# Expert weights laid out in 128-row tiles on the host; token-row selection and hidden transpose read contiguous columns

A Trainium2 kernel in raw Bass, reviewed for correctness before it was run.

## The reference

~~~python
import math
import jax, jax.numpy as jnp
from jax import lax
import numpy as np
D_MODEL = 1024
BATCH = 1
SEQ = 512
DEPTH = 2
HEAD_DIM = 64
MIX_WIDTH = D_MODEL
HG_WIDTH = MIX_WIDTH // 4
S5_WIDTH = MIX_WIDTH // 4
ATTN_WIDTH = MIX_WIDTH - HG_WIDTH - S5_WIDTH
HG_HEADS = HG_WIDTH // HEAD_DIM
HG_CHUNK = 16
ATTN_HEADS = ATTN_WIDTH // HEAD_DIM
KV_HEADS = 2
KV_WIDTH = KV_HEADS * HEAD_DIM
Q_BLOCK = 128
ROPE_THETA = 10000.0
GRID_W = 64
S5_CH_PER_GROUP = 16
S5_GROUPS = S5_WIDTH // S5_CH_PER_GROUP
S5_STATE = 64
N_EXPERT_GROUPS = 4
EXPERTS_PER_GROUP = 8
N_EXPERTS = N_EXPERT_GROUPS * EXPERTS_PER_GROUP
TOP_K_IN_GROUP = 2
EXPERT_FF = D_MODEL // 2
MOE_BLOCK = 128
NORM_EPS = 1e-6
IN_SPLITS = (HG_WIDTH, HG_WIDTH, HG_WIDTH, HG_WIDTH, HG_WIDTH, ATTN_WIDTH, KV_WIDTH, KV_WIDTH, S5_WIDTH)
IN_WIDTH = sum(IN_SPLITS)
IN_OFFSETS = tuple(sum(IN_SPLITS[:i + 1]) for i in range(len(IN_SPLITS) - 1))
kernel_name = "hybrid_hgrn2_gqa_s5_hmoe_encoder"
def rms_norm(x, g):
    xf = x.astype(jnp.float32)
    y = xf * lax.rsqrt(jnp.mean(xf * xf, axis=-1, keepdims=True) + NORM_EPS)
    return (y * g.astype(jnp.float32)).astype(x.dtype)
def split_heads(t, n_heads):
    B, S, _ = t.shape
    return t.reshape(B, S, n_heads, -1).transpose(0, 2, 1, 3)
def gla_chunkwise(q, k, v, log_f):
    B, H, S, dk = q.shape
    dv = v.shape[-1]
    n_chunks = S // HG_CHUNK
    rs = lambda t: t.reshape(B, H, n_chunks, HG_CHUNK, t.shape[-1])
    q, k, v, log_f = rs(q), rs(k), rs(v), rs(log_f)
    b = jnp.cumsum(log_f, axis=3)
    b_last = b[:, :, :, -1:, :]
    q_dec = q * jnp.exp(b)
    k_dec = k * jnp.exp(-b)
    scores = jnp.einsum('bhntd,bhnsd->bhnts', q_dec, k_dec)
    mask = jnp.tril(jnp.ones((HG_CHUNK, HG_CHUNK), dtype=bool))
    scores = jnp.where(mask, scores, 0.0)
    o_intra = jnp.einsum('bhnts,bhnsv->bhntv', scores, v)
    k_end = k * jnp.exp(b_last - b)
    chunk_kv = jnp.einsum('bhntd,bhntv->bhndv', k_end, v)
    chunk_decay = jnp.exp(b_last[:, :, :, 0, :])
    def step(state, inp):
        dec, kv = inp
        return dec[..., None] * state + kv, state
    _, s_start = lax.scan(step, jnp.zeros((B, H, dk, dv), jnp.float32),
                          (jnp.moveaxis(chunk_decay, 2, 0), jnp.moveaxis(chunk_kv, 2, 0)))
    s_start = jnp.moveaxis(s_start, 0, 2)
    o_inter = jnp.einsum('bhntd,bhndv->bhntv', q_dec, s_start)
    return (o_intra + o_inter).reshape(B, H, S, dv)
def hgrn2_mixer(q, i, g, zf, zb, lb, norm_g):
    B, S, _ = q.shape
    qh = split_heads(jax.nn.silu(q.astype(jnp.float32)), HG_HEADS)
    vh = split_heads(i.astype(jnp.float32), HG_HEADS)
    def log_forget(z, lbd):
        return jnp.logaddexp(jnp.log1p(-lbd) + jax.nn.log_sigmoid(z.astype(jnp.float32)), jnp.log(lbd))
    lf_f = split_heads(log_forget(zf, lb[0]), HG_HEADS)
    lf_b = split_heads(log_forget(zb, lb[1]), HG_HEADS)
    flip = lambda t: jnp.flip(t, axis=2)
    o_f = gla_chunkwise(qh, -jnp.expm1(lf_f), vh, lf_f)
    o_b = flip(gla_chunkwise(flip(qh), flip(-jnp.expm1(lf_b)), flip(vh), flip(lf_b)))
    o = (o_f + o_b).transpose(0, 2, 1, 3)
    gate = jax.nn.silu(g.astype(jnp.float32)).reshape(B, S, HG_HEADS, HEAD_DIM)
    o = rms_norm(o, norm_g) * gate
    return o.reshape(B, S, HG_WIDTH).astype(q.dtype)
def axial_rope_tables(S):
    rows_count = S // GRID_W
    rows = jnp.repeat(jnp.arange(rows_count, dtype=jnp.float32), GRID_W)
    cols = jnp.tile(jnp.arange(GRID_W, dtype=jnp.float32), rows_count)
    pairs = HEAD_DIM // 4
    freqs = jnp.power(jnp.float32(ROPE_THETA), -jnp.arange(pairs, dtype=jnp.float32) / pairs)
    ang = jnp.concatenate([rows[:, None] * freqs, cols[:, None] * freqs], axis=-1)
    return jnp.cos(ang), jnp.sin(ang)
def apply_rope(x, cos, sin):
    xf = x.astype(jnp.float32).reshape(*x.shape[:-1], HEAD_DIM // 2, 2)
    x0, x1 = xf[..., 0], xf[..., 1]
    c, s = cos[None, :, None, :], sin[None, :, None, :]
    return jnp.stack([x0 * c - x1 * s, x0 * s + x1 * c], axis=-1).reshape(x.shape)
def gqa_attention(q, k, v, q_gain, k_gain, cos, sin):
    B, S, _ = q.shape
    G = ATTN_HEADS // KV_HEADS
    qh = apply_rope(rms_norm(q.reshape(B, S, ATTN_HEADS, HEAD_DIM), q_gain), cos, sin)
    kh = apply_rope(rms_norm(k.reshape(B, S, KV_HEADS, HEAD_DIM), k_gain), cos, sin).transpose(0, 2, 1, 3)
    vh = v.reshape(B, S, KV_HEADS, HEAD_DIM).astype(jnp.float32).transpose(0, 2, 1, 3)
    n_blocks = S // Q_BLOCK
    qb = qh.reshape(B, n_blocks, Q_BLOCK, KV_HEADS, G, HEAD_DIM).transpose(1, 0, 3, 4, 2, 5)
    scale = HEAD_DIM ** -0.5
    def attend(q_blk):
        s = jnp.einsum('bkgqd,bksd->bkgqs', q_blk, kh) * scale
        p = jax.nn.softmax(s, axis=-1)
        return jnp.einsum('bkgqs,bksd->bkgqd', p, vh)
    o = lax.map(attend, qb)
    return o.transpose(1, 0, 4, 2, 3, 5).reshape(B, S, ATTN_WIDTH).astype(q.dtype)
def _linear_combine(left, right):
    a_l, b_l = left
    a_r, b_r = right
    return a_r * a_l, a_r * b_l + b_r
def s5_mixer(u, a_re, a_im, log_dt, b_re, b_im, c_re, c_im, d_skip, w_glu, b_glu):
    B, S, _ = u.shape
    uf = u.astype(jnp.float32)
    ug = uf.reshape(B, S, S5_GROUPS, S5_CH_PER_GROUP).astype(jnp.complex64)
    y = d_skip.astype(jnp.float32) * uf
    for d in range(2):
        lam = lax.complex(a_re[d].astype(jnp.float32), a_im[d].astype(jnp.float32))
        dt = jnp.exp(log_dt[d].astype(jnp.float32))[:, None]
        lam_bar = jnp.exp(lam * dt)
        b_mat = lax.complex(b_re[d].astype(jnp.float32), b_im[d].astype(jnp.float32))
        b_bar = ((lam_bar - 1.0) / lam)[..., None] * b_mat
        bu = jnp.einsum('bsgc,gpc->sbgp', ug, b_bar)
        a = jnp.broadcast_to(lam_bar[None, None], (S, 1, S5_GROUPS, S5_STATE))
        _, states = lax.associative_scan(_linear_combine, (a, bu), axis=0, reverse=(d == 1))
        c_mat = lax.complex(c_re[d].astype(jnp.float32), c_im[d].astype(jnp.float32))
        y = y + jnp.real(jnp.einsum('sbgp,gcp->bsgc', states, c_mat)).reshape(B, S, S5_WIDTH)
    z = jax.nn.gelu(y)
    out = z * jax.nn.sigmoid(z @ w_glu.astype(jnp.float32) + b_glu.astype(jnp.float32))
    return out.astype(u.dtype)
def hier_moe(h, w_rg, b_rg, w_re, b_re, w_gate, w_up, w_down):
    B, S, D = h.shape
    T = B * S
    hf = h.reshape(T, D)
    tok = jnp.arange(T, dtype=jnp.int32)
    g_logits = (hf @ w_rg + b_rg).astype(jnp.float32)
    g_prob = jax.nn.softmax(g_logits, axis=-1)
    g_sel = jnp.argmax(g_logits, axis=-1).astype(jnp.int32)
    p_group = g_prob[tok, g_sel]
    e_logits = (hf @ w_re + b_re).astype(jnp.float32).reshape(T, N_EXPERT_GROUPS, EXPERTS_PER_GROUP)
    top_val, top_idx = lax.top_k(e_logits[tok, g_sel], TOP_K_IN_GROUP)
    gate = p_group[:, None] * jax.nn.softmax(top_val, axis=-1)
    expert_id = g_sel[:, None] * EXPERTS_PER_GROUP + top_idx.astype(jnp.int32)
    n_assign = T * TOP_K_IN_GROUP
    flat_e = expert_id.reshape(n_assign)
    flat_w = gate.reshape(n_assign)
    flat_tok = jnp.repeat(tok, TOP_K_IN_GROUP)
    order = jnp.argsort(flat_e)
    sorted_e, sorted_tok, sorted_w = flat_e[order], flat_tok[order], flat_w[order]
    counts = jnp.bincount(flat_e, length=N_EXPERTS)
    padded = ((counts + MOE_BLOCK - 1) // MOE_BLOCK) * MOE_BLOCK
    starts = jnp.cumsum(counts) - counts
    pends = jnp.cumsum(padded)
    pstarts = pends - padded
    dest = pstarts[sorted_e] + (jnp.arange(n_assign, dtype=jnp.int32) - starts[sorted_e])
    n_blocks = -(-n_assign // MOE_BLOCK) + N_EXPERTS
    n_rows = n_blocks * MOE_BLOCK
    buf_tok = jnp.full((n_rows,), T, jnp.int32).at[dest].set(sorted_tok)
    buf_w = jnp.zeros((n_rows,), jnp.float32).at[dest].set(sorted_w)
    blk_e = jnp.minimum(jnp.searchsorted(pends, jnp.arange(n_blocks, dtype=jnp.int32) * MOE_BLOCK, side='right'),
                        N_EXPERTS - 1)
    x_pad = jnp.concatenate([hf, jnp.zeros((1, D), hf.dtype)], axis=0)
    def expert_block(args):
        rows, e = args
        xb = x_pad[rows]
        return (jax.nn.silu(xb @ w_gate[e]) * (xb @ w_up[e])) @ w_down[e]
    ys = lax.map(expert_block, (buf_tok.reshape(n_blocks, MOE_BLOCK), blk_e))
    ys = ys.reshape(n_rows, D) * buf_w[:, None].astype(ys.dtype)
    out = jax.ops.segment_sum(ys, buf_tok, num_segments=T + 1)[:T]
    return out.reshape(B, S, D)
def setup_inputs(seed: int = 0) -> dict:
    key = jax.random.key(seed)
    ks = jax.random.split(key, 32)
    f32 = jnp.float32
    nrm = lambda k, shape, scale: scale * jax.random.normal(k, shape, f32)
    L = DEPTH
    return {
        "x": nrm(ks[0], (BATCH, SEQ, D_MODEL), 1.0),
        "norm1_g": 1.0 + nrm(ks[1], (L, D_MODEL), 0.02),
        "w_in": nrm(ks[2], (L, D_MODEL, IN_WIDTH), D_MODEL ** -0.5),
        "hgrn_lower_bounds": nrm(ks[3], (L, 2, HG_WIDTH), 0.5),
        "hgrn_norm_g": 1.0 + nrm(ks[4], (L, HEAD_DIM), 0.02),
        "attn_q_norm_g": 1.0 + nrm(ks[5], (L, HEAD_DIM), 0.02),
        "attn_k_norm_g": 1.0 + nrm(ks[6], (L, HEAD_DIM), 0.02),
        "s5_a_re": -0.5 + nrm(ks[7], (L, 2, S5_GROUPS, S5_STATE), 0.01),
        "s5_a_im": jnp.pi * jnp.arange(S5_STATE, dtype=f32) + nrm(ks[8], (L, 2, S5_GROUPS, S5_STATE), 0.01),
        "s5_log_dt": jax.random.uniform(ks[9], (L, 2, S5_GROUPS), f32, math.log(1e-3), math.log(1e-1)),
        "s5_b_re": nrm(ks[10], (L, 2, S5_GROUPS, S5_STATE, S5_CH_PER_GROUP), (2 * S5_CH_PER_GROUP) ** -0.5),
        "s5_b_im": nrm(ks[11], (L, 2, S5_GROUPS, S5_STATE, S5_CH_PER_GROUP), (2 * S5_CH_PER_GROUP) ** -0.5),
        "s5_c_re": nrm(ks[12], (L, 2, S5_GROUPS, S5_CH_PER_GROUP, S5_STATE), 0.5),
        "s5_c_im": nrm(ks[13], (L, 2, S5_GROUPS, S5_CH_PER_GROUP, S5_STATE), 0.5),
        "s5_d": nrm(ks[14], (L, S5_WIDTH), 1.0),
        "s5_w_glu": nrm(ks[15], (L, S5_WIDTH, S5_WIDTH), S5_WIDTH ** -0.5),
        "s5_b_glu": nrm(ks[16], (L, S5_WIDTH), 0.01),
        "w_out": nrm(ks[17], (L, MIX_WIDTH, D_MODEL), MIX_WIDTH ** -0.5),
        "norm2_g": 1.0 + nrm(ks[18], (L, D_MODEL), 0.02),
        "router_group_w": nrm(ks[19], (L, D_MODEL, N_EXPERT_GROUPS), D_MODEL ** -0.5),
        "router_group_b": nrm(ks[20], (L, N_EXPERT_GROUPS), 0.01),
        "router_expert_w": nrm(ks[21], (L, D_MODEL, N_EXPERTS), D_MODEL ** -0.5),
        "router_expert_b": nrm(ks[22], (L, N_EXPERTS), 0.01),
        "expert_w_gate": nrm(ks[23], (L, N_EXPERTS, D_MODEL, EXPERT_FF), D_MODEL ** -0.5),
        "expert_w_up": nrm(ks[24], (L, N_EXPERTS, D_MODEL, EXPERT_FF), D_MODEL ** -0.5),
        "expert_w_down": nrm(ks[25], (L, N_EXPERTS, EXPERT_FF, D_MODEL), EXPERT_FF ** -0.5),
        "final_norm_g": 1.0 + nrm(ks[26], (D_MODEL,), 0.02),
    }
def reference(x, norm1_g, w_in, hgrn_lower_bounds, hgrn_norm_g, attn_q_norm_g, attn_k_norm_g,
              s5_a_re, s5_a_im, s5_log_dt, s5_b_re, s5_b_im, s5_c_re, s5_c_im, s5_d, s5_w_glu, s5_b_glu,
              w_out, norm2_g, router_group_w, router_group_b, router_expert_w, router_expert_b,
              expert_w_gate, expert_w_up, expert_w_down, final_norm_g):
    S = x.shape[1]
    cos, sin = axial_rope_tables(S)
    lb_all = jnp.cumsum(jax.nn.softmax(hgrn_lower_bounds.astype(jnp.float32), axis=0), axis=0)
    lb_all = lb_all - lb_all[0:1]
    for l in range(DEPTH):
        h = rms_norm(x, norm1_g[l])
        proj = h @ w_in[l]
        hg_q, hg_i, hg_g, hg_ff, hg_fb, a_q, a_k, a_v, s5_u = jnp.split(proj, IN_OFFSETS, axis=-1)
        o_a = hgrn2_mixer(hg_q, hg_i, hg_g, hg_ff, hg_fb, lb_all[l], hgrn_norm_g[l])
        o_b = gqa_attention(a_q, a_k, a_v, attn_q_norm_g[l], attn_k_norm_g[l], cos, sin)
        o_c = s5_mixer(s5_u, s5_a_re[l], s5_a_im[l], s5_log_dt[l], s5_b_re[l], s5_b_im[l],
                       s5_c_re[l], s5_c_im[l], s5_d[l], s5_w_glu[l], s5_b_glu[l])
        mixed = jnp.concatenate([o_a, o_b, o_c], axis=-1)
        x = x + (mixed @ w_out[l]).astype(x.dtype)
        h = rms_norm(x, norm2_g[l])
        x = x + hier_moe(h, router_group_w[l], router_group_b[l], router_expert_w[l], router_expert_b[l],
                         expert_w_gate[l], expert_w_up[l], expert_w_down[l]).astype(x.dtype)
    return rms_norm(x, final_norm_g)
_drawn_inputs = setup_inputs
def setup_inputs(seed=0):
    import zlib
    import numpy as np
    out = dict(_drawn_inputs(seed))
    spreads = {}
    factors = {'attn_q_norm_g': 4.516,
     'attn_k_norm_g': 8.0,
     's5_a_re': 8.0,
     's5_b_glu': 8.0,
     'router_group_b': 2.792,
     'final_norm_g': 2.8}
    for name, (base, spread) in spreads.items():
        noise = np.random.default_rng([zlib.crc32(name.encode()), seed]).standard_normal(out[name].shape)
        drawn = base * np.exp(spread * noise) if base else spread * noise
        out[name] = __import__('jax').numpy.asarray(drawn.astype(out[name].dtype))
    for name, factor in factors.items():
        out[name] = (out[name] * factor).astype(out[name].dtype)
    return out
~~~

## The kernel before

This version passed the check below.

Parts that the change does not touch are left out, as marked.

~~~python
from contextlib import ExitStack
import numpy as np
import concourse.bass as bass
from concourse import mybir
F32 = mybir.dt.float32
I32 = mybir.dt.int32
ALU = mybir.AluOpType
ACT = mybir.ActivationFunctionType
AX = mybir.AxisListType
P = 128
D = 1024
T = 512
L = 2
NB = T // P
KT = D // P
HD = 64
HG = 4
CH = 16
NCH = T // CH
CB = P // CH
QH = 8
G5 = 16
C5 = 16
DG = 2 * G5
SC = 8
NK = T // SC
NPOW = SC + 1
NE = 32
EG = 4
EPG = NE // EG
FF = 512
FT = FF // P
CAP = 64
NOVER = (2 * T) // CAP - 1
NROWS = (NE + NOVER) * CAP
RW = EG + NE
EPS = 1e-6
SCALE = HD ** -0.5
BIG = 1000.0
NEG = 1.0e30
TWO_PI = 2.0 * np.pi
ROUND = 12582912.0
# ... lines 43 to 48 left out
CONST, CONST_W = _cols([
# ... lines 50 to 53 left out
PACK, PACK_W = _cols([
# ... lines 55 to 59 left out
def trunk(nc, x_in, w_in, w_out, pack, s5p, gains, wg, wu, wd, consts, out):
    ctx = ExitStack()
    with ctx:
        def sb(name, shape, dt=F32):
            return ctx.enter_context(nc.sbuf_tensor(name, shape, dt))
        def sem(name):
            return ctx.enter_context(nc.semaphore(name))
        u_dram = nc.dram_tensor("u_scratch", (G5, C5, SC, NK), F32).ap()
        ybuf = nc.dram_tensor("expert_rows", (NROWS, D), F32).ap()
# ... lines 69 to 73 left out
        C = sb("consts_sb", [P, CONST_W])
# ... lines 75 to 93 left out
        Z = [tile(raw, 512 * i) for i in range(HG)]
# ... lines 95 to 150 left out
        rt = [qd[:, 160 * i:160 * i + 160] for i in range(12)]
        pick = [raw[:, 256 * i:256 * i + 256].rearrange("p (b s) -> p b s", b=NB) for i in range(2)]
        pick_t = raw[:, 512:768].rearrange("p (b s) -> p b s", b=NB)
        x_rows = [raw[:, 1024 + 512 * i:1536 + 512 * i] for i in range(2)]
# ... lines 155 to 157 left out
        e_s = tile(raw, 3584)
        hid = [tile(raw, 4096 + 512 * i) for i in range(2)]
        hidT = [raw[:, 5120 + 256 * i:5376 + 256 * i].rearrange("p (k c) -> p k c", k=FT) for i in range(2)]
        y_sb = [tile(raw, 5632 + 512 * i) for i in range(2)]
        pb = [ctx.enter_context(nc.psum_tensor(f"bank{i}", [P, 512], F32)) for i in range(8)]
# ... lines 163 to 172 left out
        ZEROINGS = -(-(NROWS - NE * CAP) // P)
# ... lines 174 to 203 left out
        names = dict(
            pack="parameters loaded", gain2="norm 2 gain row loaded",
            s5p="S5 parameters loaded", h="DVE: h rows of a block",
            pe="PE: h^T and projection groups", ev_d="DVE: groups evacuated", ev_a="ACT: groups evacuated",
            dve="DVE: own chain", act="ACT: own chain", pool="Pool: own chain",
# ... lines 209 to 215 left out
            hs_m="DVE: HGRN scores masked", vb="Pool: chunk-spread v", kv="PE: chunk k v of a block",
            kv_e="ACT: chunk k v evacuated", dec="Pool: decay rows", state="DVE: chunk states",
            ho="PE: HGRN outputs of a head", ho_s="ACT: HGRN output of a pair",
            ho_q="ACT: HGRN squares", ho_m="PE: HGRN square sums", ho_r="ACT: HGRN rstd", o_a="DVE: o_a of a pair",
# ... lines 220 to 225 left out
            kp="PE: S5 kernels of a bank", ke="S5 kernels evacuated", kdiag="DVE: S5 kernel diagonal",
            m5="S5 chunk matrix loaded", rho="Pool: S5 decay rows", bt="PE: Bt of a bank", bt_e="ACT: odd banks of Bt evacuated",
            bt_v="DVE: even banks of Bt evacuated",
            xin="PE: S5 chunk inputs of a quarter", z="DVE: S5 quarters scanned",
            zs="PE: S5 states swapped", xs="DVE: S5 states", y5="PE: S5 outputs", y5_e="ACT: S5 outputs, first half",
            y5_v="DVE: S5 outputs, second half", yt="PE: S5 outputs feature-major", ge="DVE: gelu argument", gx="ACT: gelu tanh", z5="DVE: gelu",
            glu="PE: GLU products", glx="ACT: GLU tanh", o_c="DVE: o_c of a tile",
            wo="PE: output projection groups", res="DVE: residual added", rms2="ACT: norm 2 root mean squares",
            h2="DVE: h rows", h2t="PE: h^T tiles", h2_d="DVE: h^T evacuated", h2_a="ACT: h^T evacuated",
            rl="PE: router logits", gs="DVE: group logits less maximum", gx2="ACT: group exp",
            sel="DVE: experts selected", sx="ACT: exp of the second's difference", cnt="PE: positions and counts",
            dest="DVE: destinations", oc="DVE: selection chain",
            oh="DVE: selection matrix of a block", over="DVE: weights, overflow blocks", xp="PE: token rows of a block selected",
            xp_e="ACT: token rows evacuated", xt="PE: token rows transposed", xt_e="ACT: transposed rows evacuated",
            gu="PE: gate and up", ee="ACT: tanh(gate/2)", er="DVE: tanh(gate/2) read",
            ec="DVE: expert chain", hid="DVE: hidden rows", ht="PE: hidden transposed", ht_e="DVE: hidden^T evacuated",
            dn="PE: down", ye="ACT: expert rows evacuated", stored="ACT: every expert row stored",
            moe="DVE: MoE residual", rms3="ACT: root mean squares of the next norm")
        s = {k: sem(f"s_{k}") for k in names}
        slot = [sem(f"slot{i}") for i in range(6)]
        y_out = [sem(f"y_rows{i}_stored") for i in range(2)]
        def flat(ap):
            return ap.rearrange("p a b -> p (a b)")
        def linker(engine, semaphore):
            at = [0]
            def link(ins):
                at[0] += 1
                ins.then_inc(semaphore, 1)
                engine.wait_ge(semaphore, at[0])
            return link
        NG = KT + 18
        def wait_evacuated(engine, n):
            if n % 2 == 0:
                engine.wait_ge(s["ev_d"], n // 2 + 1)
            else:
                engine.wait_ge(s["ev_a"], n // 2 + 1)
        def weights(i):
            width = 512 if i < 4 else 256
            return ring[:, i, 0:8 * width].rearrange("p (k c) -> p k c", k=KT)
        w_o = [ring[:, 4 + i, :].rearrange("p (k c) -> p k c", k=KT) for i in range(2)]
        W_gate = [ring[:, 3 * i, :].rearrange("p (k c) -> p k c", k=KT) for i in range(2)]
        W_up = [ring[:, 3 * i + 1, :].rearrange("p (k c) -> p k c", k=KT) for i in range(2)]
        W_down = [ring[:, 3 * i + 2, :].rearrange("p (k c) -> p k c", k=FT) for i in range(2)]
        LOADS = [0, 0, 0, 0, 1, 1]
        NU = QH * NB
        target = {8: Z[0], 9: Z[1], 10: Z[2], 11: Z[3], 12: hq[0], 13: hq[1], 14: ak,
                  16: aq[0], 17: aq[1], 18: aq[2], 19: aq[3], 20: hg[0], 21: hg[1]}
        rope_x = [ak] + aq
        mixed = hq + aq + uT
        wg_f = wg.rearrange("e (p k) f -> e p (k f)", p=P)
        wu_f = wu.rearrange("e (p k) f -> e p (k f)", p=P)
        wd_f = wd.rearrange("e (p k) f -> e p (k f)", p=P)
        def evac_views(n):
            bank = pb[n % 4 if n >= KT else n]
            if n < KT:
                return hT[:, n, :], bank[:, :]
            if n == 15:
                return flat(av), bank[:, :]
            if n in (22, 23):
                q = 2 * (n - 22)
                return flat(hv[:, q:q + 2, :]), bank[:, :]
            if n >= 24:
                return (uT[n - 24].rearrange("p (t k) -> p t k", t=SC),
                        bank[:, :].rearrange("p (k t) -> p t k", t=SC))
            return target[n], bank[:, :]
        X_BANK = [(pb[4], pb[5]), (pb[0], pb[1]), (pb[2], pb[3]), (pb[4], pb[5])]
        R_BANK = ((pb[6], pb[7]), (pb[4], pb[5]))
        O_BANK, M_BANK = (pb[7], pb[4]), (pb[7], pb[5])
        S_BANK, T_BANK = (0, 1, 6), (2, 3, 7)
        def sync_program(sp, layer):
            with sp.If(layer < 1):
                for r in range(NE * CAP, NROWS, P):
                    n = min(P, NROWS - r)
                    sp.dma_start(ybuf[r:r + n], raw[0:n, 8192:9216]).then_inc(s_zeroed, 16)
            wait_evacuated(sp, 24)
            wait_evacuated(sp, 25)
            for i in range(2):
                sp.dma_start(u_dram[8 * i:8 * i + 8].rearrange("g c t k -> (g c) (t k)"), uT[i]).then_inc(s["u_out"], 16)
            sp.wait_ge(s["u_out"], 32)
            sp.wait_ge(s["ke_t"], HG)
            for t in range(SC):
                sp.dma_start(U5[C5 * t:C5 * t + C5], u_dram[:, :, t, :].rearrange("g c k -> c g k")).then_inc(s["u_in"], 16)
            sp.wait_ge(s["hs_pe"], HG)
            sp.wait_ge(s["head"], HG)
            sp.wait_ge(s["q_silu"], 4)
            for i in range(2):
                sp.dma_start(ring[:, 4 + i, :], w_out[layer, i]).then_inc(slot[4 + i], 16)
            sp.wait_ge(s["ho"], HG)
            sp.dma_start(s5, s5p[layer]).then_inc(s["s5p"], 16)
            sp.wait_ge(s["kdiag"], 1)
            for t in range(SC):
                rows = slice(C5 * t, C5 * t + C5)
                sp.dma_start(M5[rows, :, C5 * t:P].rearrange("p g (i c) -> p g i c", c=C5),
                             Kf[:, :, 0:SC - t, :]).then_inc(s["m5"], 16)
                if t:
                    sp.dma_start(M5[rows, :, 0:C5 * t].rearrange("p g (i c) -> p g i c", c=C5),
                                 Kb[:, :, SC - 1 - t:SC - 1, :]).then_inc(s["m5"], 16)
            sp.wait_ge(s["rho"], 1)
            sp.dma_start(gB[:, :], gains[layer * 2 + 1]).then_inc(s["gain2"], 16)
            sp.wait_ge(s["y5"], 1)
            first_e = sp.snap(layer * NE)
            second_e = sp.snap(layer * NE + 1)
            sp.dma_start(ring[:, 0, :], wg_f[first_e]).then_inc(slot[0], 16)
            sp.dma_start(ring[:, 1, :], wu_f[first_e]).then_inc(slot[1], 16)
            sp.dma_start(ring[:, 2, :], wd_f[first_e]).then_inc(slot[2], 16)
            sp.dma_start(ring[:, 3, :], wg_f[second_e]).then_inc(slot[3], 16)
            sp.wait_ge(s["wo"], 4 * NB)
            sp.dma_start(ring[:, 4, :], wu_f[second_e]).then_inc(slot[4], 16)
            sp.dma_start(ring[:, 5, :], wd_f[second_e]).then_inc(slot[5], 16)
            def gate_up(e, used, par):
                sp.wait_ge(s["gu"], used)
                sp.dma_start(ring[:, 3 * par, :], wg_f[e]).then_inc(slot[3 * par], 16)
                sp.dma_start(ring[:, 3 * par + 1, :], wu_f[e]).then_inc(slot[3 * par + 1], 16)
            def down(e, used, par):
                sp.wait_ge(s["dn"], used)
                sp.dma_start(ring[:, 3 * par + 2, :], wd_f[e]).then_inc(slot[3 * par + 2], 16)
            gate_up(sp.snap(layer * NE + 2), 1, 0)
            gate_up(sp.snap(layer * NE + 3), 2, 1)
            down(sp.snap(layer * NE + 2), 1, 0)
            with sp.Fori(2, NE // 2) as j:
                e = [sp.snap(layer * NE + j * 2 + i) for i in (-1, 0, 1)]
                used = [sp.snap(j * 2 + i) for i in (-2, -1, 0)]
                gate_up(e[1], used[1], 0)
                down(e[0], used[0], 1)
                gate_up(e[2], used[2], 1)
                down(e[1], used[1], 0)
            down(sp.snap(layer * NE + NE - 1), NE - 2, 1)
            next_layer = nc.s_assert_within(sp.snap(layer + 1), 0, L - 1,
                                            skip_runtime_bounds_check_because="used only where layer < L - 1")
            next_gain = sp.snap(layer * 2 + 2)
            sp.wait_ge(s["h2"], NB)
            sp.dma_start(gB[:, :], gains[next_gain]).then_inc(s_gain1, 16)
            with sp.If(layer < L - 1):
                sp.wait_ge(s["gu"], NE - 1)
                load_w_in(sp, next_layer, 0)
                load_w_in(sp, next_layer, 1)
            sp.wait_ge(s["dn"], NE)
            sp.wait_ge(s["over"], 1)
            n_over = sp.value_load(over_i[0:1, NOVER:NOVER + 1], min_val=0, max_val=NOVER)
            all_done = sp.snap(n_over + NE)
            with sp.If(n_over > 0):
                with sp.Fori(0, n_over) as i:
                    e_over = sp.value_load(over_i[0:1, bass.ds(i, 1)], min_val=0, max_val=NE - 1)
                    e = sp.snap(layer * NE + e_over)
                    used = sp.snap(i + NE)
                    sp.wait_ge(s["dn"], used)
                    sp.dma_start(ring[:, 3, :], wg_f[e]).then_inc(slot[3], 16)
                    sp.dma_start(ring[:, 4, :], wu_f[e]).then_inc(slot[4], 16)
                    sp.dma_start(ring[:, 5, :], wd_f[e]).then_inc(slot[5], 16)
            with sp.If(layer < L - 1):
                sp.wait_ge(s["dn"], all_done)
                sp.wait_ge(s["moe"], 2 * NB - 1)
                load_w_in(sp, next_layer, 2)
                load_w_in(sp, next_layer, 3)
                load_w_in(sp, next_layer, 4)
        def tensor_program(pe, layer):
            mm, tr = nc.tensor.matmul, nc.tensor.transpose
            def rope(j):
                pe.wait_ge(s["r_sq"], j + 1)
                if j >= 2:
                    pe.wait_ge(s["r_rs"], j - 1)
                    pe.wait_ge(s["r_done"], j - 1)
                mm(R_BANK[j % 2][0][:, :], cst("head_ones"), rope_sq[j], start=True, stop=True)
                pe.wait_ge(s["r_y"], j + 1)
                mm(R_BANK[j % 2][1][:, :], cst("rope_swap"), rope_x[j], start=True, stop=True).then_inc(s["r_pe"], 1)
            for b in range(NB):
                pe.wait_ge(s["h"], b + 1)
                for n in range(KT):
                    last = tr(pb[n][:, P * b:P * b + P], h[:, b, P * n:P * n + P], ident)
                    if b == NB - 1:
                        last.then_inc(s["pe"], 1)
            wait_evacuated(pe, KT - 2)
            wait_evacuated(pe, KT - 1)
            loaded = pe.snap(layer * 16 + 16)
            for n in range(KT, NG):
# ... lines 401 to 412 left out
                elif n in (22, 23):
                    for half in range(2):
                        b = 2 * (n - 22) + half
                        for k in range(KT):
                            last = mm(bank[:, 256 * half:256 * half + 256], hT[:, k, P * b:P * b + P],
                                      w[:, k, 256:512], start=(k == 0), stop=(k == KT - 1))
                else:
# ... lines 420 to 425 left out
            def hgrn_in(hh):
# ... lines 427 to 433 left out
                for b in range(NB):
                    last = tr(pb[0][:, P * b:P * b + P], k_end[hh][:, P * b:P * b + P], ident)
                last.then_inc(s["ke_t"], 1)
                if hh == 0:
                    pe.wait_ge(s["r_done"], 4)
                    pe.wait_ge(s["r_rs"], 5)
                for b in range(NB):
                    t = slice(P * b, P * b + P)
                    mm(pb[5][:, t], k_dec[hh][0:HD, t], q_dec[hh][0:HD, t], start=True, stop=True)
                    last = mm(pb[6][:, t], k_dec[hh][HD:P, t], q_dec[hh][HD:P, t], start=True, stop=True)
                last.then_inc(s["hs_pe"], 1)
                pe.wait_ge(s["ke_e"], hh + 1)
                kT = k_endT[hh % 2]
                for b in range(NB):
                    pe.wait_ge(s["vb"], NB * hh + b + 1)
                    v = v_blk[b]
                    mm(pb[b][:, :], kT[:, P * b:P * b + P], v, start=True, stop=True).then_inc(s["kv"], 1)
            def hgrn_out(hh):
                pe.wait_ge(s["hs_m"], hh + 1)
# ... lines 453 to 457 left out
                for b in range(NB):
                    mm(out[:, P * b:P * b + P], hv[:, b, HD * hh:HD * hh + HD], sc_a[hh % 2][:, P * b:P * b + P],
                       start=True, stop=False)
                    for c in range(CB * b, CB * b + CB):
                        t = slice(CH * c, CH * c + CH)
# ... lines 463 to 472 left out
            def head_sums(p):
# ... lines 474 to 476 left out
                else:
                    pe.wait_ge(s["hs_m"], HG)
                mm(M_BANK[p][:, :], cst("head_ones"), o_rs[p], start=True, stop=True).then_inc(s["ho_m"], 1)
            def scores(u):
                a, b = divmod(u, NB)
# ... lines 482 to 489 left out
                mm(pb[S_BANK[u % 3]][:, :], aq[a // 2][r, P * b:P * b + P], ak[r, :],
                   start=True, stop=True).then_inc(s["qk"], 1)
            def values(u):
                a, b = divmod(u, NB)
# ... lines 494 to 512 left out
            for u in range(NU):
# ... lines 514 to 520 left out
                for j in range(NB):
                    last = tr(pb[T_BANK[u % 3]][:, P * j:P * j + P], p_sb[u % 3][:, P * j:P * j + P], ident)
                last.then_inc(s["pt"], 1)
                if u >= 1:
                    values(u - 1)
            values(NU - 1)
            def projected(n, tiles, bank):
                b, half = divmod(n, 2)
                for k in tiles:
                    last = mm(bank[:, :], mixed[k][:, P * b:P * b + P], w_o[half][:, k, :],
                              start=(k == tiles[0]), stop=(k == tiles[-1]))
                last.then_inc(s["wo"], 1)
            def early(n):
# ... lines 534 to 539 left out
            pe.wait_ge(s["pt_e"], NU)
            pe.wait_ge(slot[4], 16)
            pe.wait_ge(slot[5], 16)
            early(0)
            early(1)
# ... lines 545 to 550 left out
            for q in range(8):
                if q >= 6:
                    bt_left(q - 6)
                for dg in range(4 * q, 4 * q + 4):
                    last = tr(pb[q % 6][:, P * (dg % 4):P * (dg % 4) + P],
                              BtT[:, dg, :, :].rearrange("p s c -> p (s c)"), ident)
                last.then_inc(s["bt"], 1)
            pe.wait_ge(s["ct"], 1)
            for q in range(8):
# ... lines 560 to 563 left out
                for dg in range(4 * q, 4 * q + 4):
                    zero_power, i0 = (SC - 1, 0) if dg < G5 else (0, 1)
                    last = mm(pb[(q + 2) % 6][0:C5, P * (dg % 4):P * (dg % 4) + P], BtT[:, dg, zero_power, :],
                              Ct[:, dg, i0:i0 + SC, :].rearrange("p i c -> p (i c)"), start=True, stop=True)
                last.then_inc(s["kp"], 1)
            pe.wait_ge(s["u_in"], 16 * SC)
            for q in range(4):
# ... lines 571 to 574 left out
                for i in range(8):
                    dg = 8 * q + i
                    u = U5[:, dg % G5, :] if dg < G5 else U5[:, dg % G5, ::-1]
                    c = slice(NK * i, NK * i + NK)
                    mm(X_BANK[q][0][:, c], Bt[:, dg, :], u, start=True, stop=True)
                    mm(X_BANK[q][1][0:HD, c], Bt[:, dg, HD:P], u, start=True, stop=True)
                    last = mm(X_BANK[q][1][HD:P, c], Bt[:, dg, 0:HD], u, start=True, stop=True)
                last.then_inc(s["xin"], 1)
            early(2)
            early(3)
            for q in range(4):
                pe.wait_ge(s["z"], max(q + 1, 2))
                mm(pb[q][:, :], cst("half_swap"), flat(T2[:, 8 * q:8 * q + 8, :]),
                   start=True, stop=True).then_inc(s["zs"], 1)
            early(4)
            pe.wait_ge(s["m5"], 16 * (2 * SC - 1))
# ... lines 591 to 603 left out
            for t in range(SC):
                last = tr(pb[t // 4][:, P * (t % 4):P * (t % 4) + P], Y5[:, t, :, :].rearrange("p g c -> p (g c)"), ident)
            last.then_inc(s["yt"], 1)
            early(5)
# ... lines 608 to 619 left out
            for b in range(NB):
                pe.wait_ge(s["h2"], b + 1)
                for k in range(KT):
                    last = tr(pb[k][:, P * b:P * b + P], h[:, b, P * k:P * k + P], ident)
                    if b == NB - 1:
                        last.then_inc(s["h2t"], 1)
# ... lines 626 to 629 left out
                elif k % 2:
                    pe.wait_ge(s["h2_a"], k // 2 + 1)
                else:
                    pe.wait_ge(s["h2_d"], k // 2 + 1)
                for b in range(NB):
                    last = mm(pb[b][:, 0:RW], hT[:, k, P * b:P * b + P], pcol("router_w")[:, RW * k:RW * k + RW],
                              start=(k == 0), stop=(k == KT - 1))
            last.then_inc(s["rl"], 1)
            pe.wait_ge(s["sel"], 1)
            chosen = rt[8][:, 0:NB * NE].rearrange("p (b e) -> p b e", b=NB)
            for b in range(NB):
                for c in range(b + 1):
                    mm(pb[1][:, NE * b:NE * b + NE], cst("before") if c == b else cst("ones"), chosen[:, c, :],
                       start=(c == 0), stop=(c == b))
            for c in range(NB):
                last = mm(pb[1][:, P:P + NE], cst("ones"), chosen[:, c, :], start=(c == 0), stop=(c == NB - 1))
            last.then_inc(s["cnt"], 1)
            def pick_rows(e, par):
                done, free = pe.snap(e + 1), (pe.snap(e - 1) if not isinstance(e, int) or e >= 2 else None)
                pe.wait_ge(s["oh"], done)
                if free is not None:
                    pe.wait_ge(s["xp_e"], free)
                for b in range(NB):
                    for half in range(2):
                        rows = h[:, b, :].rearrange("p (q k) -> p k q", k=KT)[:, 4 * half:4 * half + 4, :]
                        last = mm(pb[par][CAP * half:CAP * half + CAP, :].rearrange("p (k q) -> p k q", k=4),
                                  pick[par][:, b, :], rows, start=(b == 0), stop=(b == NB - 1))
                last.then_inc(s["xp"], 1)
            def turn(e, par):
                done, free = pe.snap(e + 1), (pe.snap(e) if not isinstance(e, int) or e >= 1 else None)
                pe.wait_ge(s["xp_e"], done)
                if free is not None:
                    pe.wait_ge(s["xt_e"], free)
                for k in range(4):
                    last = mm(pb[7][:, P * k:P * k + P], x_rows[par][:, P * k:P * k + P], ident, start=True, stop=True)
                last.then_inc(s["xt"], 1)
            def gate_up(e, par, loads):
                done, free = pe.snap(e + 1), (pe.snap(e - 1) if not isinstance(e, int) or e >= 2 else None)
                lot = [pe.snap((LOADS[3 * par + i] + loads) * 16) for i in range(2)]
                pe.wait_ge(s["xt_e"], done)
                if free is not None:
                    pe.wait_ge(s["hid"], free)
                pe.wait_ge(slot[3 * par], lot[0])
                pe.wait_ge(slot[3 * par + 1], lot[1])
                for k in range(KT):
                    mm(pb[2 + par][0:CAP, :], xT[par][:, k, :], W_gate[par][:, k, :], start=(k == 0), stop=(k == KT - 1))
                    last = mm(pb[2 + par][CAP:P, :], xT[par][:, k, :], W_up[par][:, k, :],
                              start=(k == 0), stop=(k == KT - 1))
                last.then_inc(s["gu"], 1)
            def hidden(e, par):
                done, free = pe.snap(e + 1), (pe.snap(e) if not isinstance(e, int) or e >= 1 else None)
                pe.wait_ge(s["hid"], done)
                if free is not None:
                    pe.wait_ge(s["ht_e"], free)
                pe.wait_ge(s["res"], 4 * NB)
                mm(pb[4][:, 0:CAP], hid[par][0:CAP, 0::FT], ident[0:CAP, 0:CAP], start=True, stop=True)
                for k in range(1, FT):
                    last = tr(pb[4][:, CAP * k:CAP * k + CAP], hid[par][0:CAP, k::FT], ident[0:CAP, 0:CAP])
                last.then_inc(s["ht"], 1)
            def down(e, par, loads):
                done, free = pe.snap(e + 1), (pe.snap(e - 1) if not isinstance(e, int) or e >= 2 else None)
                lot = pe.snap((LOADS[3 * par + 2] + loads) * 16)
                pe.wait_ge(s["ht_e"], done)
                if free is not None:
                    pe.wait_ge(s["ye"], free)
                pe.wait_ge(slot[3 * par + 2], lot)
                for k in range(FT):
                    mm(pb[5 + par][0:CAP, :], hidT[par][:, k, :], W_down[par][:, k, 0:512],
                       start=(k == 0), stop=(k == FT - 1))
                    last = mm(pb[5 + par][CAP:P, :], hidT[par][:, k, :], W_down[par][:, k, 512:1024],
                              start=(k == 0), stop=(k == FT - 1))
                last.then_inc(s["dn"], 1)
            pick_rows(0, 0)
            pick_rows(1, 1)
            turn(0, 0)
            gate_up(0, 0, 1)
            turn(1, 1)
            pick_rows(2, 0)
            def step(e, par, loads, turned=True, picked=True):
                gate_up(e + 1, 1 - par, loads + par)
                hidden(e, par)
                if turned:
# ... lines 712 to 737 left out
        def scalar_program(act, layer):
            A = nc.scalar.activation
# ... lines 740 to 772 left out
            def q_copies(p):
                act.wait_ge(s["q_silu"], p + 1)
                for i in range(2):
                    for half in range(2):
                        A(q_dec[2 * p + i][HD * half:HD * half + HD, :], hq[p][HD * i:HD * i + HD, :],
                          ACT.Copy, scale=0.5).then_inc(s["q_copy"], 1)
            def rope_square(j):
# ... lines 780 to 908 left out
            def gate_exp(e, par):
# ... lines 910 to 913 left out
                A(e_e[0:CAP, :], pb[2 + par][0:CAP, :], ACT.Tanh, scale=0.5).then_inc(s["ee"], 1)
            def rows(e, par, before):
                done, stored = act.snap(e + 1), act.snap(before * 32)
                row = act.snap(e * CAP)
# ... lines 918 to 929 left out
            rows_in(2, 0)
            def step(e, par, before, more=True):
                gate_exp(e + 1, 1 - par)
                turned(e + 2, par)
# ... lines 934 to 964 left out
        def vector_program(dve, layer):
            V = nc.vector
            TS, TT, STT = V.tensor_scalar, V.tensor_tensor, V.scalar_tensor_tensor
# ... lines 968 to 1283 left out
            def selection(e, par):
# ... lines 1285 to 1294 left out
                dve.wait_ge(s["oc"], steps[1])
                TT(pick[par], pick[par], pick_t, ALU.add).then_inc(s["oh"], 1)
            selection(0, 0)
            selection(1, 1)
# ... lines 1299 to 1316 left out
            def hidden_rows(e, par):
# ... lines 1318 to 1324 left out
                V.memset(small[:, 62:63], 0.0).then_inc(s["er"], 1)
                TT(hid[par][0:CAP, :], e_s[0:CAP, :], bottom, ALU.mult).then_inc(s["hid"], 1)
            def hidden_t(e, par):
                done, free = dve.snap(e + 1), (dve.snap(e - 1) if not isinstance(e, int) or e >= 2 else None)
                dve.wait_ge(s["ht"], done)
                if free is not None:
                    dve.wait_ge(s["dn"], free)
                V.tensor_copy(flat(hidT[par]), pb[4][:, 0:FT * CAP]).then_inc(s["ht_e"], 1)
            hidden_rows(0, 0)
            selection(2, 0)
            def step(e, par, more=True):
                if more:
                    selection(e + 3, 1 - par)
# ... lines 1338 to 1367 left out
        def pool_program(pool, layer):
            G = nc.gpsimd
            TS, TT = G.tensor_scalar, G.tensor_tensor
# ... lines 1371 to 1485 left out
            w2 = lambda ap: ap.rearrange("p i d -> p (i d)")
            for to, a_, b_, sub in ((A1, ("is_re", Wr), ("is_im", Wi), False), (A2, ("is_im", Wr), ("is_re", Wi), True),
                                    (A3, ("is_re", Wr), ("is_im", Wi), True), (A4, ("is_im", Wr), ("is_re", Wi), False)):
                t = s_tmp[:, 0:NPOW * DG]
                link(TS(w2(to), w2(a_[1]), cst(a_[0]), None, ALU.mult))
# ... lines 1491 to 1493 left out
            def times(to, dg, i0, n, down_, pr, pi, vr, vi, tmp_):
                for k, (pwr, val) in enumerate(((pr, vr), (pi, vi))):
# ... lines 1496 to 1500 left out
                    link(TT(tmp_ if k else to, w, v, ALU.mult))
                return TT(to, to, tmp_, ALU.add)
            forward, backward = slice(0, G5), slice(G5, DG)
            t8 = s_tmp[:, 0:G5 * SC * C5].rearrange("p (d i c) -> p d i c", d=G5, i=SC)
            t9 = s_tmp[:, 0:G5 * NPOW * C5].rearrange("p (d i c) -> p d i c", d=G5, i=NPOW)
            pool.wait_ge(s["o_a"], 2)
            link(times(BtT[:, forward, :, :], forward, 0, SC, True, A1, A2, b_re, b_im, t8))
            times(BtT[:, backward, :, :], backward, 0, SC, False, A1, A2, b_re, b_im, t8).then_inc(s["bc"], 1)
            pool.wait_ge(s["bc"], 1)
# ... lines 1510 to 1520 left out
        with nc.Fori(0, L) as layer:
            with nc.Block() as block:
# ... lines 1523 to 1535 left out
                def _(pool):
                    pool_program(pool, layer)
            numbers = [q.num for q in [*s.values(), *slot, *y_out]]
            assert max(numbers) - min(numbers) + 1 == len(numbers)
            nc.multi_engine_barrier(list(nc.engines), sems_to_clear=range(min(numbers), max(numbers) + 1))
# ... lines 1541 to 1553 left out
TURN = (6.28125, float(np.float32(TWO_PI - 6.28125)), float(TWO_PI - 6.28125 - np.float32(TWO_PI - 6.28125)))
PI_DOWN = 3.1415925
def constants():
# ... lines 1557 to 1561 left out
    q = np.arange(P)[None, :]
    put("ident", p == q)
    same = (p // CH) == (q // CH)
    put("mask_f", same & (p <= q))
# ... lines 1566 to 1590 left out
    put("eps", EPS)
    return c
def kernel(**inputs):
    import concourse.bacc as bacc
    from concourse.bass_utils import run_bass_kernel_spmd
    a = {k: np.asarray(v) for k, v in inputs.items()}
    f = np.ascontiguousarray
    w = a["w_in"].reshape(L, KT, P, 2304)
    head = lambda at, i: np.arange(at + HD * i, at + HD * i + HD)
    z = np.concatenate([np.concatenate([head(768, i), head(1024, i)]) for i in range(HG)])
    heads = np.concatenate([head(0, i) for pair in range(4) for i in (pair, pair + 4)])
    order = [z, np.concatenate([np.arange(0, 256), np.arange(1792, 2048)]), 1280 + heads,
             np.concatenate([np.arange(512, 768), np.arange(256, 512)]), np.arange(2048, 2304)]
    w_in = f(np.concatenate([w[..., o].transpose(0, 2, 1, 3).reshape(L, P, -1) for o in order], axis=2))
    mixed = np.concatenate([np.arange(256), 256 + heads, np.arange(768, 1024)])
    w_out = f(a["w_out"][:, mixed].reshape(L, KT, P, 2, 512).transpose(0, 3, 2, 1, 4).reshape(L, 2, P, 4096))
    pack = np.zeros((L, P, PACK_W), np.float32)
    def put(name, value):
        at, n = PACK[name]
        pack[:, :, at:at + n] = value
    bounds = a["hgrn_lower_bounds"].reshape(L, 2, HG, HD).transpose(1, 3, 0, 2).reshape(P, L * HG)
    put("lb", bounds[None])
    put("lb_sum", np.array([[0.0] + [1.0 if 1 <= j <= l else 0.0 for j in range(1, L)] for l in range(L)])[:, None, :])
    twice = lambda v: np.concatenate([v, v], axis=1)[:, :, None]
    put("hgrn_g", twice(a["hgrn_norm_g"]))
    put("q_g", twice(a["attn_q_norm_g"]))
    put("k_g", twice(a["attn_k_norm_g"]))
    put("s5_d", a["s5_d"].reshape(L, 2, P).transpose(0, 2, 1))
    put("b_glu", a["s5_b_glu"].reshape(L, 2, P).transpose(0, 2, 1))
    put("router_b", np.concatenate([a["router_group_b"], a["router_expert_b"]], axis=1)[:, None, :])
    rw = np.concatenate([a["router_group_w"], a["router_expert_w"]], axis=2).reshape(L, KT, P, RW)
    put("router_w", rw.transpose(0, 2, 1, 3).reshape(L, P, KT * RW))
    put("w_glu", a["s5_w_glu"].reshape(L, 2, P, 256).transpose(0, 2, 1, 3).reshape(L, P, 512))
    both = lambda v: np.concatenate([v, v], axis=1)
    put("a_re", both(a["s5_a_re"].transpose(0, 3, 1, 2).reshape(L, HD, DG)))
    put("a_im", both(a["s5_a_im"].transpose(0, 3, 1, 2).reshape(L, HD, DG)))
    put("log_dt", a["s5_log_dt"].reshape(L, 1, DG))
    s5p = np.zeros((L, P, S5P_W), np.float32)
    def put5(name, value):
        at, n = S5P[name]
        s5p[:, :, at:at + n] = np.concatenate([value, value], axis=1)
    for part in ("re", "im"):
        put5("b_" + part, a["s5_b_" + part].transpose(0, 3, 1, 2, 4).reshape(L, HD, DG * C5))
        put5("c_" + part, a["s5_c_" + part].transpose(0, 4, 1, 2, 3).reshape(L, HD, DG * C5))
    rows = np.concatenate([np.stack([a["norm1_g"], a["norm2_g"]], axis=1).reshape(2 * L, D), a["final_norm_g"][None]])
    gains = f(np.broadcast_to(rows[:, None, :], (2 * L + 1, P, D)))
    arrays = {
        "x_in": f(a["x"].reshape(T, D)), "w_in": w_in, "w_out": w_out, "pack": pack, "s5p": s5p, "gains": gains,
        "wg": f(a["expert_w_gate"].reshape(L * NE, D, FF)),
        "wu": f(a["expert_w_up"].reshape(L * NE, D, FF)), "wd": f(a["expert_w_down"].reshape(L * NE, FF, D)),
        "consts": constants(),
    }
    nc = bacc.Bacc("TRN2", target_bir_lowering=False, num_devices=1)
    args = [nc.dram_tensor(name, v.shape, F32, kind="ExternalInput").ap() for name, v in arrays.items()]
    out = nc.dram_tensor("out", (T, D), F32, kind="ExternalOutput").ap()
    trunk(nc, *args, out)
    r = run_bass_kernel_spmd(nc, [arrays], core_ids=[0])
    return np.asarray(r.results[0]["out"]).reshape(1, T, D)
~~~

## The change

The MoE stage contracted over rows numbered `p * tiles + k`, so selecting token rows and transposing hidden rows read their operands with strides of 8 and 4 elements. This version numbers the contraction rows tile-major, `k * 128 + p`. The host reorders the gate, up and down weights into `[expert, 128, tiles * width]`, so each expert remains one contiguous DMA per matrix. On the chip, the selection matmuls and hidden transposes then use plain contiguous slices.

~~~diff
--- before.py
+++ after.py
@@ -271,11 +271,8 @@
         target = {8: Z[0], 9: Z[1], 10: Z[2], 11: Z[3], 12: hq[0], 13: hq[1], 14: ak,
                   16: aq[0], 17: aq[1], 18: aq[2], 19: aq[3], 20: hg[0], 21: hg[1]}
         rope_x = [ak] + aq
         mixed = hq + aq + uT
-        wg_f = wg.rearrange("e (p k) f -> e p (k f)", p=P)
-        wu_f = wu.rearrange("e (p k) f -> e p (k f)", p=P)
-        wd_f = wd.rearrange("e (p k) f -> e p (k f)", p=P)
         def evac_views(n):
             bank = pb[n % 4 if n >= KT else n]
             if n < KT:
                 return hT[:, n, :], bank[:, :]
@@ -324,22 +321,22 @@
             sp.dma_start(gB[:, :], gains[layer * 2 + 1]).then_inc(s["gain2"], 16)
             sp.wait_ge(s["y5"], 1)
             first_e = sp.snap(layer * NE)
             second_e = sp.snap(layer * NE + 1)
-            sp.dma_start(ring[:, 0, :], wg_f[first_e]).then_inc(slot[0], 16)
-            sp.dma_start(ring[:, 1, :], wu_f[first_e]).then_inc(slot[1], 16)
-            sp.dma_start(ring[:, 2, :], wd_f[first_e]).then_inc(slot[2], 16)
-            sp.dma_start(ring[:, 3, :], wg_f[second_e]).then_inc(slot[3], 16)
+            sp.dma_start(ring[:, 0, :], wg[first_e]).then_inc(slot[0], 16)
+            sp.dma_start(ring[:, 1, :], wu[first_e]).then_inc(slot[1], 16)
+            sp.dma_start(ring[:, 2, :], wd[first_e]).then_inc(slot[2], 16)
+            sp.dma_start(ring[:, 3, :], wg[second_e]).then_inc(slot[3], 16)
             sp.wait_ge(s["wo"], 4 * NB)
-            sp.dma_start(ring[:, 4, :], wu_f[second_e]).then_inc(slot[4], 16)
-            sp.dma_start(ring[:, 5, :], wd_f[second_e]).then_inc(slot[5], 16)
+            sp.dma_start(ring[:, 4, :], wu[second_e]).then_inc(slot[4], 16)
+            sp.dma_start(ring[:, 5, :], wd[second_e]).then_inc(slot[5], 16)
             def gate_up(e, used, par):
                 sp.wait_ge(s["gu"], used)
-                sp.dma_start(ring[:, 3 * par, :], wg_f[e]).then_inc(slot[3 * par], 16)
-                sp.dma_start(ring[:, 3 * par + 1, :], wu_f[e]).then_inc(slot[3 * par + 1], 16)
+                sp.dma_start(ring[:, 3 * par, :], wg[e]).then_inc(slot[3 * par], 16)
+                sp.dma_start(ring[:, 3 * par + 1, :], wu[e]).then_inc(slot[3 * par + 1], 16)
             def down(e, used, par):
                 sp.wait_ge(s["dn"], used)
-                sp.dma_start(ring[:, 3 * par + 2, :], wd_f[e]).then_inc(slot[3 * par + 2], 16)
+                sp.dma_start(ring[:, 3 * par + 2, :], wd[e]).then_inc(slot[3 * par + 2], 16)
             gate_up(sp.snap(layer * NE + 2), 1, 0)
             gate_up(sp.snap(layer * NE + 3), 2, 1)
             down(sp.snap(layer * NE + 2), 1, 0)
             with sp.Fori(2, NE // 2) as j:
@@ -368,11 +365,11 @@
                     e_over = sp.value_load(over_i[0:1, bass.ds(i, 1)], min_val=0, max_val=NE - 1)
                     e = sp.snap(layer * NE + e_over)
                     used = sp.snap(i + NE)
                     sp.wait_ge(s["dn"], used)
-                    sp.dma_start(ring[:, 3, :], wg_f[e]).then_inc(slot[3], 16)
-                    sp.dma_start(ring[:, 4, :], wu_f[e]).then_inc(slot[4], 16)
-                    sp.dma_start(ring[:, 5, :], wd_f[e]).then_inc(slot[5], 16)
+                    sp.dma_start(ring[:, 3, :], wg[e]).then_inc(slot[3], 16)
+                    sp.dma_start(ring[:, 4, :], wu[e]).then_inc(slot[4], 16)
+                    sp.dma_start(ring[:, 5, :], wd[e]).then_inc(slot[5], 16)
             with sp.If(layer < L - 1):
                 sp.wait_ge(s["dn"], all_done)
                 sp.wait_ge(s["moe"], 2 * NB - 1)
                 load_w_in(sp, next_layer, 2)
@@ -650,11 +647,10 @@
                 if free is not None:
                     pe.wait_ge(s["xp_e"], free)
                 for b in range(NB):
                     for half in range(2):
-                        rows = h[:, b, :].rearrange("p (q k) -> p k q", k=KT)[:, 4 * half:4 * half + 4, :]
-                        last = mm(pb[par][CAP * half:CAP * half + CAP, :].rearrange("p (k q) -> p k q", k=4),
-                                  pick[par][:, b, :], rows, start=(b == 0), stop=(b == NB - 1))
+                        last = mm(pb[par][CAP * half:CAP * half + CAP, :], pick[par][:, b, :],
+                                  h[:, b, 512 * half:512 * half + 512], start=(b == 0), stop=(b == NB - 1))
                 last.then_inc(s["xp"], 1)
             def turn(e, par):
                 done, free = pe.snap(e + 1), (pe.snap(e) if not isinstance(e, int) or e >= 1 else None)
                 pe.wait_ge(s["xp_e"], done)
@@ -681,11 +677,11 @@
                 pe.wait_ge(s["hid"], done)
                 if free is not None:
                     pe.wait_ge(s["ht_e"], free)
                 pe.wait_ge(s["res"], 4 * NB)
-                mm(pb[4][:, 0:CAP], hid[par][0:CAP, 0::FT], ident[0:CAP, 0:CAP], start=True, stop=True)
+                mm(pb[4][:, 0:CAP], hid[par][0:CAP, 0:P], ident[0:CAP, 0:CAP], start=True, stop=True)
                 for k in range(1, FT):
-                    last = tr(pb[4][:, CAP * k:CAP * k + CAP], hid[par][0:CAP, k::FT], ident[0:CAP, 0:CAP])
+                    last = tr(pb[4][:, CAP * k:CAP * k + CAP], hid[par][0:CAP, P * k:P * k + P], ident[0:CAP, 0:CAP])
                 last.then_inc(s["ht"], 1)
             def down(e, par, loads):
                 done, free = pe.snap(e + 1), (pe.snap(e - 1) if not isinstance(e, int) or e >= 2 else None)
                 lot = pe.snap((LOADS[3 * par + 2] + loads) * 16)
@@ -1633,12 +1629,13 @@
         put5("b_" + part, a["s5_b_" + part].transpose(0, 3, 1, 2, 4).reshape(L, HD, DG * C5))
         put5("c_" + part, a["s5_c_" + part].transpose(0, 4, 1, 2, 3).reshape(L, HD, DG * C5))
     rows = np.concatenate([np.stack([a["norm1_g"], a["norm2_g"]], axis=1).reshape(2 * L, D), a["final_norm_g"][None]])
     gains = f(np.broadcast_to(rows[:, None, :], (2 * L + 1, P, D)))
+    def by_tile(v, tiles):
+        return f(v.reshape(L * NE, tiles, P, -1).transpose(0, 2, 1, 3).reshape(L * NE, P, -1))
     arrays = {
         "x_in": f(a["x"].reshape(T, D)), "w_in": w_in, "w_out": w_out, "pack": pack, "s5p": s5p, "gains": gains,
-        "wg": f(a["expert_w_gate"].reshape(L * NE, D, FF)),
-        "wu": f(a["expert_w_up"].reshape(L * NE, D, FF)), "wd": f(a["expert_w_down"].reshape(L * NE, FF, D)),
+        "wg": by_tile(a["expert_w_gate"], KT), "wu": by_tile(a["expert_w_up"], KT), "wd": by_tile(a["expert_w_down"], FT),
         "consts": constants(),
     }
     nc = bacc.Bacc("TRN2", target_bir_lowering=False, num_devices=1)
     args = [nc.dram_tensor(name, v.shape, F32, kind="ExternalInput").ap() for name, v in arrays.items()]
~~~

## The check

The check is the build for the chip, then a run in the instruction-level simulator with its race detector on. The run must end, and the outputs must be finite and agree with the reference within bounds. The ways it can end:

A. it passes
B. a data race: two accesses to the same memory (SBUF, PSUM or DRAM) that nothing orders, a PSUM bank conflict among them
C. a semaphore race: a wait that different increments can meet, or an increment or clear that is not ordered with a wait and can change what the wait sees
D. deadlock or hang: instructions wait on each other for ever, whether the build finds the cycle, the simulator stops, or the run times out
E. NaN or inf turns up in an output or on the way
F. wrong values: finite, but they differ from the reference by more than the check allows
G. a read of memory that was never written or still holds another tile's data, or an access out of bounds
H. the build refuses the kernel: no space, an operand or instruction that the hardware rules do not allow, or a check of the builder such as low-precision accumulation
I. the chip stops the program with an error

## The review, before the run

**Gate and up contraction, the main risk.** Weights and activations must agree on which row of D sits at (partition q, tile k).
- Before: `"e (p k) f -> e p (k f)"` put row 8q+k there, and `rearrange("p (q k) -> p k q", k=KT)` picked column 8q+k of `h`.
- After: `by_tile(v, KT)` reshapes (2,32,1024,512) to (64,8,128,512), transposes to (64,128,8,512) and flattens to (64,128,4096). Partition q, block k holds row 128k+q.
- `W_gate` and `W_up` still view the slot as `"p (k c) -> p k c", k=KT`, so c is 512 wide. This matches.
- `h[:, b, 512 * half:512 * half + 512]` puts column 512·half+128·j+q at position 128·j+q of the half's partitions. That is tile k=4·half+j, row q.
- The old output also held k=4·half+j at `(k q)` position 128·j+q. The contract with `turn` and the elided copies into `xT` is therefore unchanged. Sample: half 1, j=2, q=5 gives D row 773 on both sides.

**Down contraction.**
- `by_tile(v, FT)` gives (64,4,128,1024), then (64,128,4096). Partition q, block k holds F row 128k+q.
- `hidden` now transposes `hid[par][0:CAP, P * k:P * k + P]` into columns 64k..64k+63 of `pb[4]`. Partition q holds F column 128k+q, which matches.
- The k=0 block was changed too, to `0:P`, so no old stride remains there.
- Gate and up columns keep natural F order, and down columns keep natural D order in halves `0:512` and `512:1024`. Stored rows and the residual gather see the same layout.

**DMA.**
- The tensors are declared from `v.shape`, so `wg[e]` is [128,4096] against `ring[:, i, :]` of the same shape.
- The old rearranged view was already 16 KiB contiguous per partition. Transfer shape and byte count are identical.
- A dynamic index on an unrearranged parameter is already used in `s5p[layer]` and `w_out[layer, i]`.
- The leading size is 64 as before, and the largest index is 32+31=63.
- All DMAs that used `wg_f`, `wu_f` or `wd_f` are in `sync_program`, which is shown whole. The initial, steady and overflow loads are all converted.

**PSUM.**
- Each selection matmul writes 64 partitions × 512 fp32, one bank.
- The two halves occupy quadrants 0–1 and 2–3. Their interleaved `start=(b == 0)` flags therefore clear separate regions, as the Trainium skill's PSUM page states for bank × quadrant. The partition ranges are unchanged.
- In `hidden`, the opening `mm` has `start=True`, and the later transposes write disjoint columns. This is also unchanged.

**Semaphores.**
- No wait or increment is edited. `xp`, `xt`, `gu`, `ht` and `dn` still rise once per block, and each slot still rises by 16 per load.
- Faster PE instructions change timing only. Bank reuse is still guarded by `xp_e`, `xt_e`, `hid`, `ht_e` and `ye`.

**Initialised data.**
- The two 512-column slices cover all 1024 columns of `h`.
- The four 128-column slices cover all 512 columns of `hid`, which `TT(hid[par][0:CAP, :], ...)` writes in full.

**Operand legality.** The new slices are unit-step 2-D patterns, simpler than the 3-D or strided ones they replace. lhsT is [128,64], rhs is [128,512] and the output is [64,512]. The transpose takes [64,128] into [128,64].

**Host code.** `by_tile` uses `f`, `L`, `NE` and `P`, all in scope. `ascontiguousarray` makes the transposed result dense.

**Numerics.** Only the fp32 summation order inside the expert products changes. The router path uses its own `hT` and `router_w` and is untouched. A rounding difference from layer 0 could flip a near-tied choice in layer 1, but that is remote.

**Least trusted place.** The elided ScalarE copy of `pb[7]` into `xT` must still order tiles by half and j. Its input keeps the same index meaning and the earlier version passed, so this is closed.

Chances: A 94%, B 1%, C 0.5%, D 0.5%, E 0.5%, F 2%, G 0.5%, H 1%, I 0%.

Forecast: A

## The result

The version passed the check. It also gave the right result on a Trainium2 chip.

## Which parts matter

Each of these was run through the same check:

- the change without its part at lines 654 to 656 (from `rows = h[:, b, :].rearrange("p (q k) -> p k q", k=KT)[:, 4 * half:4 * `) of the kernel before: gave wrong values ("output 0 (1, 512, 1024): relative error 5.546e-01 (under 2e-2 is asked for); farthest at (0, 272, 277): 5.715636730194092 for -3.4870457649230957")

## Why

The change renumbers the contraction rows of the expert matrices. A contraction gives the same sum, up to fp32 rounding, under any numbering, provided both operands use the same one. Two pairings had to move on both sides, gate and up weights with token rows and down weights with hidden rows, and the printed code shows both moving.

**Weights against token rows, D = 1024.** `by_tile(a["expert_w_gate"], KT)` puts row 128k+q at partition q, block k, and the unchanged view `"p (k c) -> p k c"` of the ring slot reads it there. `h[:, b, 512 * half:512 * half + 512]` puts column 512·half+128·j+q at free position 128·j+q. That is tile 4·half+j, row q. The old rearranged slice filled the same positions with column 8q+4·half+j, so `turn` and the later copies receive the same tile arrangement.

The part-left-out run confirms this pairing. With the new weights and the old strided selection, activations held row 8q+k against weights holding row 128k+q. These agree only where 7q = 127k, at (q, k) = (0, 0) and (127, 7), which is 2 of 1024 rows. Every value stayed finite, and the check reported a relative error of 5.546e-01 against the 2e-2 allowed.

**Down weights against hidden rows, F = 512.** `by_tile(a["expert_w_down"], FT)` puts row 128k+q at partition q, block k. The slices `hid[par][0:CAP, 0:P]` and `hid[par][0:CAP, P * k:P * k + P]` turn column 128k+q onto partition q of block k. The first block is a separate `mm` line, so it needed its own edit. Leaving `0::FT` there would have paired hidden column 4q with down row q in one of four tiles. That slip was not run.

**The host reorder.** Shapes give little protection. `by_tile` applied to the down weights with `KT` in place of `FT` would still produce `[64, 128, 4096]`, because 8·128·512 equals 512·1024. Omitting the tile reorder and reshaping to `[64, 128, -1]` would restore the old numbering, also in the same shape. Either would be expected to build and give finite wrong values; neither was run.

**DMA and slots.** `wg[e]`, `wu[e]` and `wd[e]` are `[128, 4096]` against `ring[:, i, :]`. The old view was also 16 KiB contiguous per partition, so the transfer keeps its form. Each load still ends in `.then_inc(slot[...], 16)`, and the waits on `gu` and `dn` before a slot is refilled are untouched. The overflow loads were converted along with the others.

**PSUM.** The two selection halves still write partitions 0–63 and 64–127 of `pb[par]`, one bank wide. Their accumulations are open together, each begun by `start=(b == 0)`. They lie in different 32-partition quadrants, which the Trainium skill's "PSUM — Partial Sum Buffer" page gives as independent groups. Bank reuse is still held by `pe.wait_ge(s["xp_e"], free)` and `pe.wait_ge(s["ht_e"], free)`.

**What is not settled.** Only the selection part was left out in a run. The hidden slices and the host reorder were not tested separately; their need follows from the index arithmetic. No timings are shown, so the evidence does not say whether contiguous operands made the kernel faster.

## On a chip

The simulator pass leaves open whether the two accumulations open together in one bank, in different quadrants, behave the same in silicon. The PSUM page of the skill says they are independent, and the reported Trainium2 run gave the right result. Whether the contiguous reads save time there is not shown by any timing.

## The review in hindsight

The forecast was right. The step that decided it was the index comparison for both contractions: "`h[:, b, 512 * half:512 * half + 512]` puts column 512·half+128·j+q at position 128·j+q of the half's partitions", set against row 128k+q in the weights. The run with the old selection restored shows that the result depends on the first of these agreements, since breaking it alone gave wrong values. The review also noticed that the first hidden block has its own line and had been converted.

One real flaw is small. "Faster PE instructions change timing only" states a speed gain that no measurement shown supports. The conclusion drawn there does not need it, because the waits guard bank reuse at any speed.

The review's DMA bullets compare shapes and byte counts, which is right for the transfer but cannot tell the two row numberings apart. The review's separate index check covered that.

## What to carry to other kernels

When a change renumbers a contraction dimension, write the source row held at (partition, tile) for both operands and compare the formulas, including any first iteration written as its own line. Matching shapes, semaphores and finite outputs do not show that the numberings agree: with only the token-row selection left in the old order, this kernel ran to the end and gave a relative error of 0.55. Convert the host layout and every on-chip operand contracted against it in one change.
